# A change to a kernel

A Trainium2 kernel in raw Bass. Each change is traced through the code before it is run; then its result is given, and at the end why.

## The inputs

From the reference program:

~~~python
D_MODEL = 1024
BATCH = 1
SEQ = 512
DEPTH = 1
DEC_BATCH = 1
DEC_SEQ = 64
PAST_LEN = 1024
CHUNK = 64
D_MIX = D_MODEL
D_POOL = D_MIX // 2
POOL_WINDOWS = (2, 4, 8, 16)
N_POOL_GROUPS = len(POOL_WINDOWS)
POOL_GROUP_W = D_POOL // N_POOL_GROUPS
POOL_HIST = max(POOL_WINDOWS) - 1
D_FOX = D_MIX - D_POOL
FOX_HEADS = 8
FOX_HEAD_DIM = D_FOX // FOX_HEADS
Q_BLOCK = 128
N_MEM = 256
MEM_HEADS = 4
MEM_HEAD_DIM = D_MODEL // MEM_HEADS
D_FF = ((8 * D_MODEL // 3 + 127) // 128) * 128
CONV_W = 3
D_IN = D_POOL + 3 * D_FOX + FOX_HEADS
FORGET_BIAS = 3.0
EPS = 1e-6
kernel_name = 'hybrid_pool_fox_stream_encoder_step'
_drawn_inputs = setup_inputs
def setup_inputs(seed: int = 0) -> dict:
    key = jax.random.key(seed)
    ks = jax.random.split(key, 32)
    f32 = jnp.float32
    nrm = lambda k, shape, s: jax.random.normal(k, shape, f32) * s
    inp = {
        'x_prompt': nrm(ks[0], (BATCH, SEQ, D_MODEL), 1.0),
        'x_sample': nrm(ks[1], (DEC_BATCH, DEC_SEQ, D_MODEL), 1.0),
        'cache_fox_k': nrm(ks[2], (DEPTH, DEC_BATCH, PAST_LEN, FOX_HEADS, FOX_HEAD_DIM), 1.0),
        'cache_fox_v': nrm(ks[3], (DEPTH, DEC_BATCH, PAST_LEN, FOX_HEADS, FOX_HEAD_DIM), 1.0),
        'cache_fox_logf': jax.nn.log_sigmoid(FORGET_BIAS + nrm(ks[4], (DEPTH, DEC_BATCH, PAST_LEN, FOX_HEADS), 1.0)),
        'state_pool': nrm(ks[5], (DEPTH, DEC_BATCH, POOL_HIST, D_POOL), 1.0),
        'state_ffn_conv': nrm(ks[6], (DEPTH, DEC_BATCH, CONV_W - 1, D_FF), 1.0),
        'cache_mem_k': nrm(ks[7], (DEPTH, DEC_BATCH, N_MEM, MEM_HEADS, MEM_HEAD_DIM), 1.0),
        'cache_mem_v': nrm(ks[8], (DEPTH, DEC_BATCH, N_MEM, MEM_HEADS, MEM_HEAD_DIM), 1.0),
        'mem_prompt': nrm(ks[9], (BATCH, N_MEM, D_MODEL), 1.0),
        'g_mix': 1.0 + nrm(ks[10], (DEPTH, D_MODEL), 0.05),
        'w_in': nrm(ks[11], (DEPTH, D_MODEL, D_IN), D_MODEL ** -0.5),
        'b_f': FORGET_BIAS + nrm(ks[12], (DEPTH, FOX_HEADS), 0.5),
        'w_pool': nrm(ks[13], (DEPTH, N_POOL_GROUPS, POOL_GROUP_W, POOL_GROUP_W), POOL_GROUP_W ** -0.5),
        'pool_scale': 1.0 + nrm(ks[14], (DEPTH, D_POOL), 0.1),
        'w_o': nrm(ks[15], (DEPTH, D_MIX, D_MODEL), D_MIX ** -0.5),
        'g_xq': 1.0 + nrm(ks[16], (DEPTH, D_MODEL), 0.05),
        'g_mkv': 1.0 + nrm(ks[17], (DEPTH, D_MODEL), 0.05),
        'w_mq': nrm(ks[18], (DEPTH, D_MODEL, D_MODEL), D_MODEL ** -0.5),
        'w_mk': nrm(ks[19], (DEPTH, D_MODEL, D_MODEL), D_MODEL ** -0.5),
        'w_mv': nrm(ks[20], (DEPTH, D_MODEL, D_MODEL), D_MODEL ** -0.5),
        'w_mo': nrm(ks[21], (DEPTH, D_MODEL, D_MODEL), D_MODEL ** -0.5),
        'g_ffn': 1.0 + nrm(ks[22], (DEPTH, D_MODEL), 0.05),
        'w_up': nrm(ks[23], (DEPTH, D_MODEL, 2 * D_FF), D_MODEL ** -0.5),
        'conv_w': nrm(ks[24], (DEPTH, CONV_W, D_FF), CONV_W ** -0.5),
        'conv_b': nrm(ks[25], (DEPTH, D_FF), 0.01),
        'w_down': nrm(ks[26], (DEPTH, D_FF, D_MODEL), D_FF ** -0.5),
        'g_final': 1.0 + nrm(ks[27], (D_MODEL,), 0.05),
    }
    return inp
def setup_inputs(seed=0):
    import zlib
    import numpy as np
    out = dict(_drawn_inputs(seed))
    spreads = {}
    factors = {'cache_fox_logf': 3.535, 'g_xq': 8.0, 'conv_b': 8.0}
    for name, (base, spread) in spreads.items():
        noise = np.random.default_rng([zlib.crc32(name.encode()), seed]).standard_normal(out[name].shape)
        drawn = base * np.exp(spread * noise) if base else spread * noise
        out[name] = __import__('jax').numpy.asarray(drawn.astype(out[name].dtype))
    for name, factor in factors.items():
        out[name] = (out[name] * factor).astype(out[name].dtype)
    return out
~~~

## The kernel

This version passes the check below. Parts that the changes do not touch are left out, as marked.

~~~python
from contextlib import ExitStack
import concourse.bass as bass
from concourse import mybir
from concourse.alu_op_type import AluOpType as ALU
ACT = mybir.ActivationFunctionType
F32 = mybir.dt.float32
F32R = mybir.dt.float32r
X = mybir.AxisListType.X
P = 128
EPS = 1e-6
MASKED = -1e30
DMA_SCRATCH = 3072
class Tally:
    def __init__(self, sem):
        self.sem, self.now = sem, 0
# ... lines 16 to 18 left out
def build(nc, a, o):
    TP, D = a["x_prompt"].shape[1:]
    TS = a["x_sample"].shape[1]
    T = TP + TS
    H = T // 2
    KT = D // P
    PAST, HEADS, DH = a["cache_fox_k"].shape[2:]
    DFOX = HEADS * DH
    PAIRS = HEADS // 2
    NHIST, DPOOL = a["state_pool"].shape[2:]
    GROUPS = DPOOL // P
# ... lines 30 to 33 left out
    NT = TP // P
    CT = PAST // P
# ... lines 36 to 38 left out
    D_IN = DPOOL + 3 * DFOX + HEADS
# ... lines 40 to 76 left out
    with ctx:
        slab_bytes = (nc.sbuf_bytes_remaining - 96) // 32 * 32
        slab_at = (nc.sbuf_base + 31) // 32 * 32
        ctx.enter_context(nc.sbuf_tensor("slab", [P, slab_bytes // 4], F32))
        at = {}
        here = [0]
        def place(name, shape, dtype=F32):
# ... lines 84 to 89 left out
            return nc.alloc_sbuf_tensor_at(name, shape, dtype, offset=slab_at + at[name])
        w_raw = [place(f"w_raw{s}", [P, D]) for s in range(2)]
# ... lines 92 to 97 left out
        ident = place("ident", [P, P])
        causal = place("causal", [P, P])
        causal_s = place("causal_s", [P, DH])
# ... lines 101 to 110 stand in the diff
        inv_rms = place("inv_rms", [P, T])
        logf = place("logf", [HEADS, T])
# ... lines 113 to 118 stand in the diff
        decay_s = place("decay_s", [P, KEYS])
        prob_s = place("prob_s", [P, KEYS])
        assert here[0] <= at["b_lo"] + 4 * GROUPS * T
# ... lines 122 to 126 left out
        assert here[0] <= at["b_hi"] + 4 * GROUPS * T
        here[0] = phase
        v_both = place("v_both", [P, NT, HEADS, 2, DH], F32R)
        own_both = place("own_both", [TS, HEADS, 2, DH], F32R)
# ... lines 131 to 148 left out
        x_tok = place("x_tok", [P, NT + 1, D])
# ... lines 150 to 162 left out
        wf_raw = place("wf_raw", [P, KT, HEADS])
        wf_hi = place("wf_hi", [P, KT, P], F32R)
        wf_both = place("wf_both", [P, KT, P], F32R)
        cl_tok = place("cl_tok", [P, CT, HEADS])
        rows_in = place("rows_in", [P, 3, P])
# ... lines 168 to 280 left out
        y_total = place("y_total", [P, T])
        assert here[0] <= slab_bytes
        ps = [ctx.enter_context(nc.psum_tensor(f"ps{n}", [P, 2, 512], F32)) for n in range(4)]
        ACC, SC, OB = ps[0:2], ps[2], ps[3]
        TB = [ps[1][:, 0], ps[1][:, 1]]
        def sem(name):
            return ctx.enter_context(nc.semaphore(name))
        weight_landed = [sem("weight_landed0"), sem("weight_landed1")]
# ... lines 289 to 295 stand in the diff
        consts_ready, masks_ready, masks_split = sem("consts_ready"), sem("masks_ready"), sem("masks_split")
        x_squared, x_rms, x_scale = sem("x_squared"), sem("x_rms"), sem("x_scale")
        weight_first_landed, weight_first_hi, weight_first_lo = (
            sem("weight_first_landed"), sem("weight_first_hi"), sem("weight_first_lo"))
# ... lines 300 to 303 left out
        hs_turned, hs_gained, h_turned, h_hi_ready, h_lo_ready = (
            sem("hs_turned"), sem("hs_gained"), sem("h_turned"), sem("h_hi_ready"), sem("h_lo_ready"))
# ... lines 306 to 334 left out
        sum_ready, mean_done, root_done, rms_ready = sem("sum_ready"), sem("mean_done"), sem("root_done"), sem("rms_ready")
# ... lines 336 to 354 left out
        conv_tok_ready = sem("conv_tok_ready")
        y_turned, y_by_act, y_by_dve = sem("y_turned"), sem("y_by_act"), sem("y_by_dve")
# ... lines 357 to 367 left out
        def project(slot, x_hi, x_lo, acc, feature_tiles, total, ready=None, late=1, first=0, last=None):
            last = total - 1 if last is None else last
            for k in feature_tiles:
# ... lines 371 to 373 left out
                for w, x in ((w_hi, x_hi), (w_hi, x_lo), (w_lo, x_hi)):
                    for h in range(2):
                        mm = nc.tensor.matmul(acc[:, h, 0:H], w[slot][:, c], x[:, k, h * H:h * H + H],
                                              start=(k == first and w is w_hi and x is x_hi),
                                              stop=(k == last and w is w_lo))
            if feature_tiles[-1] == last:
                mm.then_inc(weight_used, 1)
# ... lines 381 to 386 left out
        def round_weights(eng, n, slot, late=False):
# ... lines 388 to 391 left out
            nc.scalar.activation(w_hi[slot][:], w_raw[slot][:], ACT.Copy).then_inc(weight_hi_ready, 1)
# ... lines 393 to 450 left out
        def query_pieces(q, acc, half):
            at_p = Q_AT[1] + half * H
            first = [(q[0:DH, half * H:half * H + H], acc[0:DH, half, 0:H])]
# ... lines 454 to 480 left out
        w_in = a["w_in"][0]
        cols_k = "(k p) c -> p k c"
# ... lines 483 to 505 left out
        def turn_bank(k):
            return (SC[:, 1], OB[:, 0])[k % 2]
# ... lines 508 to 511 left out
        def take_turns(eng, copy, which):
            for n in which:
# ... lines 514 to 521 left out
                else:
                    for t in range(NT + 1):
                        r = P if t < NT else TS
                        ins = copy(gate_tok[0:r, t, :], bank[0:r, t * HEADS:t * HEADS + HEADS])
# ... lines 526 to 536 left out
            return x[:, 2 * m:2 * m + 2, 0:TP]
        def sample_values():
            return OB[:].rearrange("p b (f c t) -> p (b f) c t", f=MH, c=2)
# ... lines 540 to 548 stand in the diff
            return y_total[:] if m == 0 else y_squares[:, m % 2, :]
        def y_half(t, h):
            return y_tok[0:token_rows(t), t, h * 4 * P:(h + 1) * 4 * P]
        LAST_DOWN = KT * (len(CHUNKS) - 1)
        X_SQUARED, SUMS = NT + 1, 2 * (KT + 1)
# ... lines 554 to 598 left out
        BLOCK_STEPS = {0: [("last mix", 2)], 1: [("whole low", 2)], 2: [("mixed low", 2)], 3: [("whole", 3)],
                       4: [("first mix", 3), ("last mix", 3)], 6: [("whole low", 3)], 7: [("mixed low", 3)]}
        @block.sync
# ... lines 602 to 615 stand in the diff
            sp.dma_start(hist_tok[0:NHIST, :], a["state_pool"][0, 0]).then_inc(more_rows_landed, 16)
            def load(n, slot, source, shape=None):
                if not isinstance(n, int) or n >= 2:
                    sp.wait_ge(weight_lo_ready, n - 1)
                dst = w_raw[slot][:]
                if shape is not None:
                    dst = dst[:, 0:shape[0] * shape[1]].rearrange("p (k c) -> p k c", k=shape[0])
                sp.dma_start(dst, source).then_inc(weight_landed[slot], 16)
            for n in range(2, 4):
                load(W_V + n, n % 2, w_in[2 * n * P:2 * n * P + 2 * P, v_cols].rearrange(cols_k, p=P), (2, DFOX))
            for j in range(PAIRS):
                for c in range(2):
                    at_col = DPOOL + c * DFOX + j * P
                    load(W_QK + 2 * j + c, c, w_in[:, at_col:at_col + P].rearrange(cols_k, p=P), (KT, P))
                if j == 0:
                    sp.wait_ge(x_kept, KT + 1)
                    sp.dma_start(x_dram, x_keep[:].rearrange("p k t -> p (k t)")).then_inc(x_saved, 16)
# ... lines 633 to 636 left out
            sp.wait_ge(x_saved, 16)
            sp.wait_ge(pv_done, N_ENTRIES)
            sp.dma_start(x_t[:].rearrange("p k t -> p (k t)"), x_dram).then_inc(x_saved, 16)
# ... lines 640 to 644 left out
            def raw_tile(r):
                kind, k, i = SLOTS[FIRST_OF_RAW[r]][0:3]
                f0, nf = CHUNKS[k]
                if r >= 2:
                    sp.wait_ge(slot_lo_ready, FIRST_OF_RAW[r - 1])
                if kind == "up":
                    for half in range(2):
                        col = half * DFF + (f0 + i) * P
                        sp.dma_start(tile_raw[r % 2][:, :, half * P:half * P + P],
                                     a["w_up"][0][:, col:col + P].rearrange(cols_k, p=P)).then_inc(raw_landed[r % 2], 16)
                else:
                    source = a["w_down"][0, f0 * P:(f0 + nf) * P, 2 * i * P:2 * (i + 1) * P].rearrange(cols_k, p=P)
                    sp.dma_start(tile_raw[r % 2][:, 0:nf, :], source).then_inc(raw_landed[r % 2], 16)
            by_columns(W_O + 2, a["w_o"][0], off=(2 * P, 3 * P), rounds=KT // 2 - 1)
            for i in range(2 * KT):
                w = (a["w_mk"][0] if i < KT else a["w_mv"][0])[i % KT * P:i % KT * P + P, :]
                if i == 4:
                    sp.wait_ge(weight_used, W_O + KT)
                elif i != 5:
                    sp.wait_ge(weight_lo_ready, W_MK + i - (1 if i < 4 else 3))
                raw, landed, _ = memory_raw(i)
                sp.dma_start(raw[:], w).then_inc(landed, 16)
# ... lines 667 to 669 left out
            raw_tile(0)
            by_columns(w_all - 2, a["w_up"][0], off=((PLAIN - 1) * P, DFF + (PLAIN - 1) * P), step=P, rounds=1)
            sp.wait_ge(weight_lo_ready, w_all)
# ... lines 673 to 680 stand in the diff
            sp.wait_ge(v_stored, 16)
            N_STORED = 1 + 2 + 2 + 2 + 2 + 2
            sp.wait_ge(stored, 16 * N_STORED)
        @block.gpsimd
        def _(pool):
# ... lines 686 to 689 left out
            def small(dst, src):
                pool.dma_start(dst, src).then_inc(small_landed, 16)
            nc.gpsimd.memset(eps[:], EPS).then_inc(early_ready, 1)
            nc.gpsimd.memset(stat[:], 1.0).then_inc(early_ready, 1)
            after(nc.gpsimd.memset(ident[:], 0.0))
            nc.gpsimd.affine_select(out=ident[:], in_=ident[:], compare_op=ALU.not_equal, fill=1.0, base=0,
                                    pattern=[[-1, P]], channel_multiplier=1).then_inc(early_ready, 1)
            n = KT
# ... lines 698 to 715 stand in the diff
            nc.gpsimd.affine_select(out=causal[:], in_=causal[:], compare_op=ALU.is_ge, fill=MASKED, base=0,
# ... lines 717 to 722 stand in the diff
            pool.dma_start(o["fox_v_prompt"][0, 0].rearrange("(t p) h d -> p t (h d)", p=P), v_out[:, 0:NT, :]).then_inc(v_stored, 16)
            pool.wait_ge(v_copied, NT + 1)
            pool.dma_start(o["fox_v_sample"][0, 0].rearrange("t h d -> t (h d)"), v_out[0:TS, NT, :]).then_inc(stored, 16)
# ... lines 726 to 733 left out
            def expand_decay(j, h):
# ... lines 735 to 741 left out
                nc.gpsimd.tensor_tensor(last, last, causal[:], ALU.add).then_inc(decay_ready[h], 1)
# ... lines 743 to 763 left out
            def mask_sample(j):
                pool.wait_ge(decay_s_landed, 32 * (j + 1))
                pool.wait_ge(masks_split, 2)
                nc.gpsimd.tensor_tensor(decay_s[:, PAST:KEYS], decay_s[:, PAST:KEYS], causal_s[:],
                                        ALU.add).then_inc(decay_s_ready, 1)
# ... lines 769 to 861 left out
            pool.wait_ge(conv_tok_ready, 1)
# ... lines 863 to 865 left out
        def _(act):
# ... lines 867 to 870 left out
            def copy(out, x, scale=1.0):
                return nc.scalar.activation(out, x, ACT.Copy, scale=scale)
            act.wait_ge(early_ready, 2)
# ... lines 874 to 882 stand in the diff
                act.wait_ge(h_turned, k + 1)
                copy(a_hi[:, k, 0:TP], turn_bank(k), g_mix[:, k:k + 1]).then_inc(h_hi_ready, 1)
            def keep(k):
                act.wait_ge(h_lo_ready, k + 1)
                copy(x_keep[:, k, 0:TP], turn_bank(k)).then_inc(x_kept, 1)
            def normed_high(k):
# ... lines 889 to 897 stand in the diff
            copy(w_hi[0][:, 0:DFOX], w_raw[0][:, 0:DFOX]).then_inc(weight_first_hi, 1)
# ... lines 899 to 914 stand in the diff
            turned_hi(3)
            round_weights(act, 2, 0)
            keep(3)
            turned_hi(4)
            keep(4)
# ... lines 920 to 923 left out
            keep(5)
# ... lines 925 to 927 left out
            keep(6)
            act.wait_ge(consts_ready, 10)
            act.wait_ge(small_landed, 48)
            copy(wf_hi[:, :, 0:HEADS], wf_raw[:]).then_inc(wf_hi_ready, 1)
# ... lines 932 to 947 left out
            nc.scalar.activation(z_abs[:], z_abs[:], ACT.Ln, bias=one[0:HEADS]).then_inc(gate_act, 1)
# ... lines 949 to 1020 left out
            for s in range(STEPS):
# ... lines 1022 to 1046 left out
                if pair_after(s) is not None:
                    j_o = pair_after(s)
                    act.wait_ge(o_free, OUTPUTS * (j_o + 1))
                    copy(b_hi[:, GROUPS + j_o, :], o_sum[j_o % 2][:]).then_inc(o_hi_ready, 1)
# ... lines 1051 to 1057 left out
            def pool_result(n):
                g = U_ORDER[n]
                act.wait_ge(pool_done, n + 1)
                copy(by_half(b_hi[:, g, :]), halves(pool_bank(n)), pool_scale[:, g:g + 1]).then_inc(pool_hi_ready, 1)
# ... lines 1062 to 1087 left out
            def residual_steps(w0, first, sums):
                with act.Fori(0, KT // 2) as i:
                    for c in range(2):
                        k = i * 2 + c
                        round_weights(act, k + (w0 + 2), c, late=w0 == W_MO)
                        act.wait_ge(gained_ready, k + (first + 1))
                        copy(a_hi[:, bass.ds(k, 1), :].rearrange("p k t -> p (k t)"),
                             gained[:]).then_inc(act_hi_ready, 1)
                        act.wait_ge(sum_ready, k + sums)
                        nc.scalar.activation(squares[:], x_t[:, bass.ds(k, 1), :].rearrange("p k t -> p (k t)"),
                                             ACT.Square).then_inc(squared, 1)
            def root(n, bank):
                act.wait_ge(mean_done, n)
                nc.scalar.activation(by_half(inv_rms[:]), bank[:, :, 0:H], ACT.Sqrt, bias=eps[:]).then_inc(root_done, 1)
# ... lines 1102 to 1135 left out
            for t in range(MT):
                copy(mv_hi[:, 0, t, :].rearrange("p (b c) -> p b c", b=2), ACC[t][:], stat[:, 20 + t:21 + t]).then_inc(kv_hi, 1)
# ... lines 1138 to 1148 left out
            def exponentials_of(s):
# ... lines 1150 to 1153 left out
                for q in range(4):
                    ins = nc.scalar.activation(mp[0:r, s % 2, q, :], memory_scores(s)[0:r, q // 2, q % 2 * MEM:q % 2 * MEM + MEM], ACT.Exp,
                                               bias=mem_stat[0:r, s % 2, 4 + q:5 + q], accum_out=mem_stat[0:r, s % 2, 8 + q:9 + q])
# ... lines 1157 to 1262 left out
            for g, (kind, k, e, q, _, _) in enumerate(SLOTS):
# ... lines 1264 to 1284 left out
                if kind == "down" and f0 + nf == NF:
                    if (e, q) == (1, 0):
                        nc.scalar.activation(stat[:, 62:63], stat[:, 61:62], ACT.Sqrt)
                    for m in SQUARES_AT.get((e, q), ()):
                        act.wait_ge(down_taken, LAST_DOWN + m + 1)
                        if m >= 3:
                            act.wait_ge(sum_ready, SUMS + m - 2)
                        nc.scalar.activation(y_squared(m), x_t[:, m, :], ACT.Square).then_inc(x_squared, 1)
                        copy(y_gained[:, m, :], x_t[:, m, :], g_final[:, m:m + 1]).then_inc(y_by_act, 1)
                    if (e, q) == (2, 0):
                        act.wait_ge(y_turned, 1)
                        copy(conv_tok[:], ps[2][0:4 * NF, 0, 0:P]).then_inc(conv_tok_ready, 1)
# ... lines 1297 to 1310 stand in the diff
            add, mult, sub = ALU.add, ALU.mult, ALU.subtract
            def after(ins):
                link.inc(ins)
                dve.wait_ge(dve_link, link.now)
            bank = OB[:, 1]
            def turned_lo(k):
                dve.wait_ge(h_hi_ready, k + 1)
                scaled_minus(a_lo[:, k, 0:TP], turn_bank(k), g_mix[:, k:k + 1], f32(a_hi[:, k, 0:TP])).then_inc(h_lo_ready, 1)
# ... lines 1319 to 1331 left out
            minus(w_lo[0][:, 0:DFOX], w_raw[0][:, 0:DFOX], f32(w_hi[0][:, 0:DFOX])).then_inc(weight_first_lo, 1)
# ... lines 1333 to 1337 left out
            minus(w_lo[0][:, DFOX:2 * DFOX], w_raw[0][:, DFOX:2 * DFOX], f32(w_hi[0][:, DFOX:2 * DFOX])).then_inc(weight_lo_ready, 1)
# ... lines 1339 to 1343 left out
            dve.wait_ge(masks_ready, 1)
            for h in range(2):
                r = slice(h * DH, h * DH + DH)
# ... lines 1347 to 1352 stand in the diff
            nc.vector.tensor_copy(u_all[:, :, NHIST + TP:U_S],
                                  bank[:, 256:256 + 16 * GROUPS].rearrange("p (g t) -> p g t", t=16)[:, :, 0:NHIST]).then_inc(cols_ready, 1)
            dve.wait_ge(x_rms, 1)
            nc.vector.reciprocal(stat[:, 48:48 + NT + 1], stat[:, 8:8 + NT + 1]).then_inc(x_scale, 1)
# ... lines 1357 to 1383 left out
            nc.vector.tensor_copy(wf_both[:, :, 0:HEADS], f32(wf_hi[:, :, 0:HEADS])).then_inc(wf_ready, 1)
# ... lines 1385 to 1394 left out
            nc.vector.tensor_tensor(vs_sum[:], vs_sum[:], SC[0:TS, 0], add).then_inc(vs_ready, 1)
# ... lines 1396 to 1402 left out
            nc.vector.tensor_copy(by_half(z[:]), OB[GATE_LO:GATE_LO + HEADS, :, 0:H]).then_inc(gate_low, 1)
            dve.wait_ge(gate_low, 1)
            nc.vector.scalar_tensor_tensor(by_half(z[:]), OB[0:HEADS, :, 0:H], b_f[:], by_half(z[:]), add,
                                           add).then_inc(gate_dve, 1)
# ... lines 1407 to 1416 left out
            nc.vector.tensor_copy(log_s[:, 0:PAST].rearrange("h (b t) -> h b t", b=2), SC[0:HEADS]).then_inc(gate_dve, 1)
# ... lines 1418 to 1485 left out
            for s in range(STEPS):
# ... lines 1487 to 1489 left out
                if s < N_ENTRIES:
# ... lines 1491 to 1500 left out
                    if e < 2 * NT:
# ... lines 1502 to 1505 left out
                        nc.vector.tensor_tensor_reduce(
                            prob_p[:, prompt_slot(s), 0:w], SC[:, s % 2, 0:w],
                            decay_p[:, e // NT, RUN[e % NT]:RUN[e % NT] + e % NT + 1, :].rearrange("p c q -> p (c q)"),
                            -1.0, 3e38, add, ALU.min, fox_stat[:, s, 0:1]).then_inc(scores_taken, 1)
                    else:
# ... lines 1511 to 1516 left out
                        nc.vector.tensor_tensor_reduce(
                            prob_s[:, c * 512:c * 512 + w], SC[:, s % 2, 0:w], decay_s[:, c * 512:c * 512 + w],
                            -1.0, 3e38, add, ALU.min, fox_stat[:, s, 0:1]).then_inc(scores_taken, 1)
# ... lines 1520 to 1524 left out
                if 0 <= g < N_ENTRIES and ends_output(g):
                    dve.wait_ge(exp_done, probs_done(g))
                    c = slice(g - len(tiles_of(g)) + 1, g + 1)
                    nc.vector.reciprocal(fox_stat[:, c, 2], fox_stat[:, c, 1]).then_inc(inverse_ready, 1)
# ... lines 1529 to 1539 left out
                if out is not None:
# ... lines 1541 to 1548 left out
                    nc.vector.tensor_tensor(upper, x, bank[0:DH, :, 0], add).then_inc(o_part, 1)
                    dve.wait_ge(o_part, 2 * n + 1)
                    nc.vector.tensor_tensor(x, upper, bank[DH:P, :, 1], add).then_inc(o_part, 1)
# ... lines 1552 to 1559 left out
                if pair_after(s) == PAIRS - 1:
                    dve.wait_ge(o_hi_ready, PAIRS)
                    minus(b_lo[:, GROUPS + PAIRS - 1, :], o_sum[(PAIRS - 1) % 2][:],
                          f32(b_hi[:, GROUPS + PAIRS - 1, :])).then_inc(o_low_last, 1)
# ... lines 1564 to 1604 left out
            def residual_steps(w0, first, gain, lo, hi):
                nc.vector.memset(square_sum[:], 0.0).then_inc(sum_ready, 1)
# ... lines 1607 to 1683 left out
            def attended_lo(m):
                if m == SAMPLE:
# ... lines 1686 to 1688 left out
                    nc.vector.tensor_tensor(mo_sample[:], mo_sample[:], sample_values()[:, :, 0, :], add).then_inc(mo_sample_ready, 1)
# ... lines 1690 to 1729 left out
            def slot_sum(g):
# ... lines 1731 to 1744 left out
                nc.vector.tensor_tensor(sum_rows(name), x, y, add).then_inc(row_sums, 1)
# ... lines 1746 to 1750 left out
            def second_tap(f):
                dve.wait_ge(conv_first, f + 1)
                nc.vector.scalar_tensor_tensor(conv_b[:, 2:TE], gate[:, 1:TE - 1], conv_par[:, 1, f:f + 1], conv_a[:, 2:TE],
                                               mult, add).then_inc(conv_ready, 1)
            def third_tap(f):
                dve.wait_ge(conv_ready, 2 * f + 1)
                nc.vector.scalar_tensor_tensor(conv_a[:, 2:TE], gate[:, 0:TE - 2], conv_par[:, 0, f:f + 1], conv_b[:, 2:TE],
                                               mult, add).then_inc(conv_ready, 1)
# ... lines 1759 to 1859 left out
            for g, (kind, k, e, q, _, _) in enumerate(SLOTS):
# ... lines 1861 to 1863 left out
                if kind == "up":
# ... lines 1865 to 1869 left out
                    if q == 3:
# ... lines 1871 to 1873 left out
                        nc.vector.tensor_tensor(gate[:, 2:2 + H], snap[0][:], up_bank(k, e, 2), add).then_inc(up_taken, 1)
# ... lines 1875 to 1877 left out
                    if q == 4:
                        dve.wait_ge(slot_used, g + 1)
                        dve.wait_ge(snapped, 3 * n + 2)
                        nc.vector.tensor_tensor(up_b[:, H:T], snap[1][:], up_bank(k, e, 0), add).then_inc(up_taken, 1)
                    if q == 5:
# ... lines 1883 to 1886 left out
                        nc.vector.tensor_tensor(gate[:, GAP + 2:TE], snap[2][:, TP - H:H], bank[:, TP - H:H], add).then_inc(up_taken, 1)
# ... lines 1888 to 1895 left out
                else:
                    slot_sum(g + AHEAD + 1)
                    if f0 + nf == NF and (e, q) in SUMS_AT:
                        m = SUMS_AT[e, q]
                        dve.wait_ge(x_squared, X_SQUARED + m + 1)
                        if m > 1:
                            dve.wait_ge(sum_ready, SUMS + m - 1)
                        nc.vector.tensor_tensor(y_total[:], y_total[:], y_squared(m), add).then_inc(sum_ready, 1)
# ... lines 1904 to 1906 left out
                    if SLOTS[g][5][2] == "1":
# ... lines 1908 to 1910 left out
                        nc.vector.tensor_tensor(x, x, halves(down_acc(k, i)), add).then_inc(down_taken, 1)
                    for what, m in BLOCK_STEPS.get(g, ()):
# ... lines 1913 to 1915 left out
                        if what == "first mix":
# ... lines 1917 to 1920 left out
                            whole_low(m)
                        if what == "mixed low":
                            mixed_low_of(m)
# ... lines 1924 to 1937 stand in the diff
            pe.wait_ge(early_ready, 3)
            pe.wait_ge(g_mix_landed, 16)
# ... lines 1940 to 1945 stand in the diff
                    ins = turn(turn_bank(k)[:, t * P:t * P + P], x_tok[:, t, k * P:k * P + P], ident[:])
                ins.then_inc(h_turned, 1)
            def scale_turn(t0, t1, r):
                for t in range(t0, t1):
                    ins = turn(bank[:, (t - t0) * P:(t - t0) * P + r], stat[0:r, 48 + t:49 + t].to_broadcast([r, P]),
                               ident[0:r, 0:r])
                ins.then_inc(scale_turned, 1)
            def values(k):
# ... lines 1954 to 1959 left out
                c = slice(sub * DFOX, sub * DFOX + DFOX)
                for t in range(NT):
                    b = ACC[t // 2][:, t % 2]
                    for x, w in ((0, w_hi), (0, w_lo), (1, w_hi)):
                        ins = mm(b, flat_a[x][:, k * T + t * P:k * T + t * P + P], w[n % 2][:, c],
                                 start=(k == 0 and x == 0 and w is w_hi), stop=(k == KT - 1 and x == 1))
                pe.wait_ge(hs_lo_ready, 1)
                pe.wait_ge(x_kept, 1)
                for w in (w_hi, w_lo):
                    ins = mm(SC[:, 0], xs_both[:, k, :], w[n % 2][:, c], start=(k == 0 and w is w_hi),
# ... lines 1970 to 1982 stand in the diff
            for k in range(KT):
                values(k)
                if k == 1:
# ... lines 1986 to 1992 stand in the diff
                        ins = turn(bank[:, 256 + 16 * g:256 + 16 * g + NHIST], hist_tok[0:NHIST, g * P:g * P + P],
                                   ident[0:NHIST, 0:NHIST])
                    ins.then_inc(cols_turned, 1)
# ... lines 1996 to 1999 left out
                if k + 2 < KT:
                    h_turn(k + 2)
# ... lines 2002 to 2193 left out
            def mean(n, value, bank):
                pe.wait_ge(sum_ready, value)
# ... lines 2196 to 2361 left out
            for c in range(2):
                pe.wait_ge(weight_lo_ready, W_UP + c + 1)
                pe.wait_ge(acc_free, A_UP + c - 1)
                for f in range(KT):
                    if c == 0:
                        pe.wait_ge(sum_ready, KT + 2 + f + 1)
# ... lines 2368 to 2371 left out
            def up_product(g, k, e, q):
                _, x, b = PRODUCTS[q]
                first = q in (0, 1, 3)
# ... lines 2375 to 2391 left out
            for g, (kind, k, e, q, _, _) in enumerate(SLOTS):
# ... lines 2393 to 2411 left out
                else:
# ... lines 2413 to 2423 left out
                    if f0 + nf == NF and (e, q) == (1, 0):
                        pe.wait_ge(up_taken, 4 * up_pair(k, nf))
                        pe.wait_ge(edges_copied, 2 * NF)
                        turn(ps[2][0:4 * NF, 0, 0:P], a_last[:].rearrange("p s f -> p (s f)"), ident[:]).then_inc(y_turned, 1)
# ... lines 2428 to 2434 left out
            def turn_gained(t, tiles):
                r = token_rows(t)
# ... lines 2437 to 2459 stand in the diff
        'cache_mem_k', 'cache_mem_v', 'mem_prompt', 'g_mix', 'w_in', 'b_f', 'w_pool', 'pool_scale', 'w_o',
        'g_xq', 'g_mkv', 'w_mq', 'w_mk', 'w_mv', 'w_mo', 'g_ffn', 'w_up', 'conv_w', 'conv_b', 'w_down', 'g_final']
def declare(nc, shapes):
    a = {n: nc.dram_tensor(f"in_{n}", shapes[n], F32, kind="ExternalInput").ap() for n in _INS}
    depth, batch, _, heads, dh = shapes['cache_fox_k']
    _, tp, d = shapes['x_prompt']
    ts = shapes['x_sample'][1]
# ... lines 2467 to 2487 left out
~~~

## The check

Each version is built for the chip and then run in the instruction-level simulator with its race detector on. The run must end, and the outputs must be finite and agree with the reference within bounds. A version can fail by a data race, a semaphore race, a deadlock, NaN or inf, wrong values, a read of memory that it has not written, or a refusal by the build. The simulator fills memory that was never written with NaN and refuses most reads of bytes that still belong to an earlier tile.

## Change 1, to the kernel above

~~~diff
--- before.py
+++ after.py
@@ -101,10 +101,10 @@
         mean_w = place("mean_w", [P, P])
         eps = place("eps", [P, 1])
         one = place("one", [P, 1])
-        NG = 5 * KT + GROUPS
+        NG = 4 * KT + GROUPS
         gains = place("gains", [P, NG])
         g_mix, g_xq, g_mkv, g_ffn = (gains[:, KT * k:KT * k + KT] for k in range(4))
-        pool_scale, g_final = gains[:, 4 * KT:4 * KT + GROUPS], gains[:, 4 * KT + GROUPS:NG]
+        pool_scale = gains[:, 4 * KT:NG]
         conv_par = place("conv_par", [P, 4, NF])
         conv_hist = place("conv_hist", [P, 2, NF])
         b_f = place("b_f", [HEADS, 1])
@@ -113,6 +113,7 @@
         a_last = place("a_last", [P, 4, NF])
         early_count = place("early_count", [P, 16])
         stat = place("stat", [P, 64])
+        g_final = stat[:, 24:24 + KT]
         mem_stat = place("mem_stat", [P, 2, 16])
         phase = here[0]
         here[0] = at["b_lo"]
@@ -289,7 +290,7 @@
         weight_hi_ready, weight_lo_ready, weight_used = sem("weight_hi_ready"), sem("weight_lo_ready"), sem("weight_used")
         acc_free = sem("acc_free")
         half_done, half_hi_ready, half_free = sem("half_done"), sem("half_hi_ready"), sem("half_free")
-        x_landed = [sem(f"x_landed{t}") for t in range(NT + 1)]
+        x_landed = [sem(f"x_landed{c}") for c in range(KT // 2 + 1)]
         g_mix_landed = sem("g_mix_landed")
         rows_landed, more_rows_landed, small_landed = sem("rows_landed"), sem("more_rows_landed"), sem("small_landed")
         early_ready = sem("early_ready")
@@ -540,9 +541,11 @@
         def sums_of(n):
             return (sum_c, sum_d) if n == 1 else (sum_a, sum_b)
         def final_bank(t):
-            return ps[(t + 2) % 4]
+            return ps[(2, 0, 1, 3, 2)[t]]
         def mean_column(t):
-            return ps[1][:, 0, t:t + 1]
+            return ps[3][:, 1, t:t + 1]
+        def y_count(t, first, others):
+            return first if t == 0 else others + t
         def token_rows(t):
             return P if t < NT else TS
         def y_squared(m):
@@ -602,14 +605,18 @@
         def _(sp):
             sp.dma_start(rows_in[0:KT, 0, :], a["g_mix"][0].rearrange("(k p) -> k p", p=P)).then_inc(g_mix_landed, 16)
             v_cols = slice(DPOOL + 2 * DFOX, DPOOL + 3 * DFOX)
-            for t in range(NT + 1):
-                x = a["x_prompt"][0, t * P:t * P + P, :] if t < NT else a["x_sample"][0]
-                sp.dma_start(x_tok[0:x.shape[0], t, :], x).then_inc(x_landed[t], 16)
-                if t == NT - 1:
-                    sp.dma_start(w_raw[0][:, 0:DFOX], w_in[0:P, v_cols]).then_inc(weight_first_landed, 16)
+            def prompt_columns(c):
+                d = slice(2 * c * P, 2 * (c + 1) * P)
+                sp.dma_start(x_tok[:, 0:NT, d], a["x_prompt"][0, 0:TP, d].rearrange("(t p) d -> p t d", p=P)).then_inc(x_landed[c], 16)
+            prompt_columns(0)
+            sp.dma_start(w_raw[0][:, 0:DFOX], w_in[0:P, v_cols]).then_inc(weight_first_landed, 16)
+            sp.dma_start(x_tok[0:TS, NT, :], a["x_sample"][0]).then_inc(x_landed[KT // 2], 16)
             sp.dma_start(w_raw[0][:, DFOX:2 * DFOX], w_in[P:2 * P, v_cols]).then_inc(weight_landed[0], 16)
+            prompt_columns(1)
             sp.dma_start(w_raw[1][:].rearrange("p (k c) -> p k c", k=2),
                          w_in[2 * P:4 * P, v_cols].rearrange(cols_k, p=P)).then_inc(weight_landed[1], 16)
+            prompt_columns(2)
+            prompt_columns(3)
             sp.dma_start(rows_in[0:3 * NF, 1, :], a["conv_w"][0].rearrange("j (f p) -> (j f) p", p=P)).then_inc(more_rows_landed, 16)
             sp.dma_start(rows_in[3 * NF:4 * NF, 1, :], a["conv_b"][0].rearrange("(f p) -> f p", p=P)).then_inc(more_rows_landed, 16)
             sp.dma_start(rows_in[0:2 * NF, 2, :], a["state_ffn_conv"][0, 0].rearrange("s (f p) -> (s f) p", p=P)).then_inc(more_rows_landed, 16)
@@ -673,8 +680,8 @@
             for r in range(1, raws):
                 raw_tile(r)
             for t in range(NT + 1):
-                sp.wait_ge(y_by_act, KT + 2 + t + 1)
-                sp.wait_ge(y_by_dve, 2 + t + 1)
+                sp.wait_ge(y_by_act, y_count(t, 10, 12))
+                sp.wait_ge(y_by_dve, y_count(t, 3, 4))
                 y = o["y_prompt"][0, t * P:t * P + P, :] if t < NT else o["y_sample"][0]
                 sp.dma_start(y, y_tok[0:y.shape[0], t, :]).then_inc(y_stored, 16)
             sp.wait_ge(y_stored, 16 * (NT + 1))
@@ -698,18 +705,14 @@
             for name in ("g_xq", "g_mkv", "g_ffn"):
                 pool.dma_start(rows_in[n:n + KT, 0, :], a[name][0].rearrange("(k p) -> k p", p=P)).then_inc(rows_landed, 16)
                 n += KT
-            pool.dma_start(rows_in[n:n + GROUPS, 0, :], a["pool_scale"][0].rearrange("(k p) -> k p", p=P)).then_inc(rows_landed, 16)
-            pool.dma_start(rows_in[n + GROUPS:NG, 0, :], a["g_final"].rearrange("(k p) -> k p", p=P)).then_inc(rows_landed, 16)
+            pool.dma_start(rows_in[n:NG, 0, :], a["pool_scale"][0].rearrange("(k p) -> k p", p=P)).then_inc(rows_landed, 16)
+            pool.dma_start(rows_in[NG:NG + KT, 0, :], a["g_final"].rearrange("(k p) -> k p", p=P)).then_inc(rows_landed, 16)
             nc.gpsimd.memset(one[:], 1.0).then_inc(consts_ready, 1)
             nc.gpsimd.memset(mean_w[:], 1.0 / D).then_inc(consts_ready, 1)
             for x in flat_a + flat_b:
                 nc.gpsimd.memset(f32(x[:, KT * T:]), 0.0).then_inc(consts_ready, 1)
             for x in (wf_hi, wf_both):
                 nc.gpsimd.memset(f32(x[:]), 0.0).then_inc(consts_ready, 1)
-            pool.wait_ge(x_landed[NT - 1], 16)
-            small(wf_raw[:], w_in[:, D_IN - HEADS:D_IN].rearrange(cols_k, p=P))
-            small(b_f[:], a["b_f"][0].rearrange("(h x) -> h x", x=1))
-            small(cl_tok[:], a["cache_fox_logf"][0, 0].rearrange("(c p) h -> p c h", p=P))
             for x in (q_hi, q_lo):
                 nc.gpsimd.memset(f32(x[:]), 0.0).then_inc(consts_ready, 1)
             after(nc.gpsimd.memset(causal[:], 0.0))
@@ -717,6 +720,10 @@
                                     pattern=[[-1, P]], channel_multiplier=1).then_inc(masks_ready, 1)
             for t in range(16):
                 nc.gpsimd.memset(early_count[:, t:t + 1], 1.0 / (t + 1))
+            pool.wait_ge(x_landed[KT // 2 - 1], 16)
+            small(wf_raw[:], w_in[:, D_IN - HEADS:D_IN].rearrange(cols_k, p=P))
+            small(b_f[:], a["b_f"][0].rearrange("(h x) -> h x", x=1))
+            small(cl_tok[:], a["cache_fox_logf"][0, 0].rearrange("(c p) h -> p c h", p=P))
             pool.wait_ge(cols_turned, 2)
             nc.gpsimd.memset(u_all[:, :, 0:NHIST], 0.0).then_inc(masks_ready, 1)
             pool.wait_ge(v_copied, NT)
@@ -874,9 +881,13 @@
             nc.scalar.activation(stat[:, 60:61], stat[:, 61:62], ACT.Sqrt)
             def squares_of(t):
                 r = P if t < NT else TS
-                act.wait_ge(x_landed[t], 16)
-                if t > 0:
-                    act.wait_ge(x_squared, t)
+                if t == NT:
+                    act.wait_ge(x_landed[KT // 2], 16)
+                else:
+                    if t == 0:
+                        for c in range(KT // 2):
+                            act.wait_ge(x_landed[c], 16)
+                    act.wait_ge(x_squared, t + 1)
                 nc.scalar.activation(square[0:r, :], x_tok[0:r, t, :], ACT.Square,
                                      accum_out=stat[0:r, t:t + 1]).then_inc(x_squared, 1)
             def turned_hi(k):
@@ -889,9 +900,6 @@
                 act.wait_ge(weight_used, k // 2 + 1)
                 act.wait_ge(normed_made, k + 1)
                 copy(a_hi[:, k, :], normed[:, k % 2, :]).then_inc(normed_hi, 1)
-            squares_of(0)
-            squares_of(1)
-            squares_of(2)
             act.wait_ge(cols_ready, 1)
             turned_hi(0)
             act.wait_ge(weight_first_landed, 16)
@@ -899,16 +907,19 @@
             turned_hi(1)
             act.wait_ge(weight_landed[0], 16)
             copy(w_hi[0][:, DFOX:2 * DFOX], w_raw[0][:, DFOX:2 * DFOX]).then_inc(weight_hi_ready, 1)
+            squares_of(NT)
             act.wait_ge(hs_gained, 1)
             copy(xs_both[:, :, 0:TS], x_gained_s[:]).then_inc(hs_hi_ready, 1)
             copy(x_keep[:, :, TP:T], SC[:, 0].rearrange("p (k t) -> p k t", k=KT)).then_inc(x_kept, 1)
             keep(0)
             keep(1)
             round_weights(act, 1, 1)
+            squares_of(0)
             turned_hi(2)
+            squares_of(1)
+            keep(2)
+            squares_of(2)
             squares_of(3)
-            keep(2)
-            squares_of(NT)
             act.wait_ge(x_squared, NT + 1)
             nc.scalar.activation(stat[:, 8:8 + NT + 1], stat[:, 0:NT + 1], ACT.Sqrt, bias=eps[:],
                                  scale=1.0 / D).then_inc(x_rms, 1)
@@ -1297,14 +1308,19 @@
             act.wait_ge(down_taken, LAST_DOWN + KT)
             copy(y_gained[:, KT - 1, :], x_t[:, KT - 1, :], g_final[:, KT - 1:KT]).then_inc(y_by_act, 1)
             act.wait_ge(y_turned, 2)
-            nc.scalar.activation(stat[:, 48:48 + NT], ps[1][:, 0, 0:NT], ACT.Sqrt, bias=eps[:]).then_inc(y_by_act, 1)
+            nc.scalar.activation(stat[:, 48:49], mean_column(0), ACT.Sqrt, bias=eps[:]).then_inc(y_by_act, 1)
+            def first_half(t):
+                act.wait_ge(y_turned, t + 4)
+                copy(y_half(t, 0), final_bank(t)[0:token_rows(t), 0], stat[0:token_rows(t), 56 + t:57 + t]).then_inc(y_by_act, 1)
+            act.wait_ge(y_by_dve, 2)
+            first_half(0)
+            act.wait_ge(y_turned, 3)
+            nc.scalar.activation(stat[:, 49:48 + NT], ps[3][:, 1, 1:NT], ACT.Sqrt, bias=eps[:]).then_inc(y_by_act, 1)
             nc.scalar.activation(stat[0:TS, 48 + NT:49 + NT], mean_column(NT)[0:TS], ACT.Sqrt,
                                  bias=eps[0:TS]).then_inc(y_by_act, 1)
-            act.wait_ge(y_by_dve, 2)
-            for t in range(NT + 1):
-                r = token_rows(t)
-                act.wait_ge(y_turned, t + 3)
-                copy(y_half(t, 0), final_bank(t)[0:r, 0], stat[0:r, 56 + t:57 + t]).then_inc(y_by_act, 1)
+            act.wait_ge(y_by_dve, 4)
+            for t in range(1, NT + 1):
+                first_half(t)
         @block.vector
         def _(dve):
             link = Tally(dve_link)
@@ -1347,6 +1363,7 @@
                 nc.vector.tensor_copy(causal_s[r, :], causal[r, r]).then_inc(masks_split, 1)
             dve.wait_ge(cols_turned, 2)
             nc.vector.tensor_copy(gains[:, KT:NG], bank[:, KT:NG])
+            nc.vector.tensor_copy(g_final, bank[:, NG:NG + KT])
             nc.vector.tensor_copy(conv_par[:].rearrange("p j f -> p (j f)"), bank[:, 64:64 + 4 * NF]).then_inc(cols_ready, 1)
             nc.vector.tensor_copy(conv_hist[:].rearrange("p s f -> p (s f)"), bank[:, 192:192 + 2 * NF]).then_inc(cols_ready, 1)
             dve.wait_ge(masks_ready, 2)
@@ -1924,14 +1941,20 @@
             dve.wait_ge(down_taken, LAST_DOWN + KT)
             dve.wait_ge(sum_ready, SUMS + KT - 3)
             nc.vector.tensor_tensor(y_squared(KT - 1), x_t[:, KT - 1, :], x_t[:, KT - 1, :], mult).then_inc(y_by_dve, 1)
-            dve.wait_ge(y_by_act, KT + 2)
-            nc.vector.reciprocal(stat[:, 56:57 + NT], stat[:, 48:49 + NT]).then_inc(y_by_dve, 1)
-            dve.wait_ge(y_by_dve, 2)
-            for t in range(NT + 1):
+            dve.wait_ge(y_by_act, 9)
+            nc.vector.reciprocal(stat[:, 56:57], stat[:, 48:49]).then_inc(y_by_dve, 1)
+            def second_half(t):
                 r = token_rows(t)
-                dve.wait_ge(y_turned, t + 3)
+                dve.wait_ge(y_turned, t + 4)
                 nc.vector.tensor_scalar(y_half(t, 1), final_bank(t)[0:r, 1], stat[0:r, 56 + t:57 + t], None,
                                         mult).then_inc(y_by_dve, 1)
+            dve.wait_ge(y_by_dve, 2)
+            second_half(0)
+            dve.wait_ge(y_by_act, 12)
+            nc.vector.reciprocal(stat[:, 57:57 + NT], stat[:, 49:49 + NT]).then_inc(y_by_dve, 1)
+            dve.wait_ge(y_by_dve, 4)
+            for t in range(1, NT + 1):
+                second_half(t)
         @block.tensor
         def _(pe):
             mm, turn = nc.tensor.matmul, nc.tensor.transpose
@@ -1940,6 +1963,8 @@
             bank = OB[:, 1]
             turn(bank[:, 0:KT], rows_in[0:KT, 0, :], ident[0:KT, 0:KT]).then_inc(cols_turned, 1)
             def h_turn(k):
+                if k % 2 == 0:
+                    pe.wait_ge(x_landed[k // 2], 16)
                 if k >= 2:
                     pe.wait_ge(x_kept, k)
                 for t in range(NT):
@@ -1970,13 +1995,9 @@
                              stop=(k == KT - 1 and w is w_lo))
                 if sub == 1:
                     ins.then_inc(weight_used, 1)
-            for t in range(NT):
-                pe.wait_ge(x_landed[t], 16)
-                for k in range(2):
-                    ins = turn(turn_bank(k)[:, t * P:t * P + P], x_tok[:, t, k * P:k * P + P], ident[:])
-                    if t == NT - 1:
-                        ins.then_inc(h_turned, 1)
-            pe.wait_ge(x_landed[NT], 16)
+            h_turn(0)
+            h_turn(1)
+            pe.wait_ge(x_landed[KT // 2], 16)
             for k in range(KT):
                 ins = turn(SC[:, 0][:, k * TS:k * TS + TS], x_tok[0:TS, NT, k * P:k * P + P], ident[0:TS, 0:TS])
             ins.then_inc(hs_turned, 1)
@@ -1986,7 +2007,7 @@
                     pe.wait_ge(rows_landed, 16 * 5)
                     pe.wait_ge(more_rows_landed, 16 * 4)
                     pe.wait_ge(cols_ready, 1)
-                    turn(bank[:, 0:NG], rows_in[0:NG, 0, :], ident[0:NG, 0:NG])
+                    turn(bank[:, 0:NG + KT], rows_in[0:NG + KT, 0, :], ident[0:NG + KT, 0:NG + KT])
                     turn(bank[:, 64:64 + 4 * NF], rows_in[0:4 * NF, 1, :], ident[0:4 * NF, 0:4 * NF])
                     turn(bank[:, 192:192 + 2 * NF], rows_in[0:2 * NF, 2, :], ident[0:2 * NF, 0:2 * NF])
                     for g in range(GROUPS):
@@ -2437,23 +2458,27 @@
                 for m in tiles:
                     ins = turn(final_bank(t)[0:r, m // 4, m % 4 * P:m % 4 * P + P], y_gained[:, m, t * P:t * P + r], ident[:])
                 return ins
+            def mean_product(t, x, first):
+                r = token_rows(t)
+                return mm(mean_column(t)[0:r], x[:, t * P:t * P + r], mean_w[:, 0:1], start=(first and t == 0),
+                          stop=(t == NT and not first), skip_group_check=(t > 0 or not first))
+            pe.wait_ge(sum_ready, SUMS + KT - 2)
+            pe.wait_ge(conv_tok_ready, 1)
+            for t in range(NT + 1):
+                mean_product(t, y_total, True)
             pe.wait_ge(y_by_act, KT - 1)
-            pe.wait_ge(conv_tok_ready, 1)
-            for t in range(3):
-                turn_gained(t, range(KT - 1))
-            pe.wait_ge(sum_ready, SUMS + KT - 2)
+            turn_gained(0, range(KT - 1))
             pe.wait_ge(y_by_dve, 1)
-            for t in range(NT + 1):
-                r = token_rows(t)
-                mm(mean_column(t)[0:r], y_total[:, t * P:t * P + r], mean_w[:, 0:1], start=True, stop=False)
-                ins = mm(mean_column(t)[0:r], y_squared(KT - 1)[:, t * P:t * P + r], mean_w[:, 0:1], start=False, stop=True)
+            mean_product(0, y_squared(KT - 1), False).then_inc(y_turned, 1)
+            for t in range(1, NT + 1):
+                ins = mean_product(t, y_squared(KT - 1), False)
             ins.then_inc(y_turned, 1)
             pe.wait_ge(y_by_act, KT)
-            for t in range(3):
-                turn_gained(t, (KT - 1,)).then_inc(y_turned, 1)
-            pe.wait_ge(y_by_act, KT + 2)
+            turn_gained(0, (KT - 1,)).then_inc(y_turned, 1)
+            turn_gained(1, range(KT)).then_inc(y_turned, 1)
+            turn_gained(2, range(KT)).then_inc(y_turned, 1)
+            pe.wait_ge(y_by_act, 12)
             turn_gained(3, range(KT)).then_inc(y_turned, 1)
-            pe.wait_ge(y_by_act, KT + 3)
             pe.wait_ge(y_by_dve, 3)
             turn_gained(NT, range(KT)).then_inc(y_turned, 1)
 _INS = ['x_prompt', 'x_sample', 'cache_fox_k', 'cache_fox_v', 'cache_fox_logf', 'state_pool', 'state_ffn_conv',
~~~

### Trace

1. Hunks in order.
   - `gains` shrinks to 36 columns; `g_final` becomes `stat[:, 24:32]`.
   - `x_landed` is indexed by column pair.
   - `final_bank` becomes ps 2,0,1,3,2; `mean_column(t)` moves to `ps[3][:, 1, t]`; `y_count` is new.
   - Sync: x loads are split by columns, and the store waits change.
   - Pool: `rows_in` slices change; the `small` loads move later.
   - ACT: `squares_of` is reordered with new waits; final roots and `first_half` are split.
   - DVE: adds a `g_final` copy; final reciprocals and `second_half` are split.
   - PE: `h_turn` gains a wait and replaces the first loop; the turn is over `NG + KT`; `mean_product` is new and the final order changes.

2. Sizes: KT = 8, NT = 4, GROUPS = 4, TS = 64. `x_landed` has 8//2 + 1 = 5 semaphores: 0..3 for column pairs, 4 for the sample. Each gets one DMA of 16, and every visible waiter asks for 16. The destination `x_tok[:, 0:NT, d]` is [128, 4, 256], and so is the rearranged source.

3. Does any turn read columns that have not landed? `h_turn(k)` waits `x_landed[k // 2]` at even k: k=0 on 0, k=2 on 1, k=6 on 3. Odd k follows its even partner on PE and reads the same 256 columns. The sample turn waits `x_landed[4]`. `h_turned` still rises once per k, through `ins.then_inc(h_turned, 1)`.

4. ACT squares: `squares_of(NT)` raises `x_squared` to 1. Tile 0 waits for all four pairs and for 1; tile 1 waits 2, tile 2 waits 3, tile 3 waits 4; the root waits 5. The shared `square` buffer is therefore rewritten only after the previous completion. The sync DMAs before `rows_in` carry no waits, so these waits cannot cycle. ACT needs `hs_gained` between them, and PE reaches the sample turns without needing squares.

5. Gains: n reaches 32. `rows_in[32:36]` gets `pool_scale` and `rows_in[36:44]` gets `g_final`; five increments match `16 * 5`. The turn covers 44 columns, below column 64. DVE copies 8..35 to `gains` and 36..43 to `stat[:, 24:32]`. The pool memset of `stat` precedes this through `early_ready`, PE and `cols_turned` 2. Printed uses of `stat` are 0..4, 8..12, 20..21, 48..52, 56..62. Uses in omitted lines cannot be judged.

6. Moved pool loads: `small_landed` 48 is still met by three DMAs, and their wait `x_landed[3]` depends only on sync. The `consts_ready` increments before them do not change in number.

7. Final counts.
   - `y_turned`: 1 conv, 2 mean 0, 3 other means, 4..8 tiles 0..4. `first_half(t)` and `second_half(t)` wait t + 4, which matches.
   - `y_by_act`: 8 after the gained copies, 9 root 0, 10 first half 0, 11 and 12 roots, 12 + t afterwards.
   - `y_by_dve`: 1 square, 2 reciprocal, 3 second half 0, 4 reciprocal, 4 + t afterwards.
   - The stores wait 10/3 for t=0, 13/5 for t=1, 16/8 for t=4. All match.

8. Is there a cycle? ACT tile 0 needs `y_turned` 4, and PE gives that after `y_by_act` 8. PE waits for 12 before tile 3; ACT reaches 12 after `y_turned` 3, tile 0's half and the two roots. DVE gives 2 from `y_by_act` 9 and 4 from 12. PE's last tile needs `y_by_dve` 3, already produced after `y_turned` 4. No cycle.

9. Written bits in the mean bank. `mean_product(0, y_total, True)` has start set with r = 128, so it clears `ps[3]` bank 1 on all four quadrants. Tiles 1..4 write columns 1..4 without start: bits are clear, so they overwrite. The second products find their bits set and add. The Trainium skill's page "PSUM — Partial Sum Buffer" describes this idiom with disjoint columns. Sums are right. The absent stop on column 0 does not matter to hardware, since `last_mm` behaves as 0x0.

10. Bank reuse. The first mean product waits `SUMS + 6`, which needs `x_squared` for m = 6 and hence `down_taken` LAST_DOWN + 7. The old code turned tile 1 into both halves of ps[3] under the same down count, so the eighth tile's accumulator was not pending there. ps[1] is now written only by tile 2 after `y_by_act` 8, which follows `down_taken` LAST_DOWN + 8. Tile 3 into ps[3] waits 12, after both column roots. Tile 4 into ps[2] waits for both halves of tile 0 to have been read.

11. Who touches `ps[3]` bank 1 once mean 0 is signalled? PE issues
    `mean_product(0, y_squared(KT - 1), False).then_inc(y_turned, 1)` and directly after it
    `for t in range(1, NT + 1): ins = mean_product(t, y_squared(KT - 1), False)`.
    No wait stands between. ACT does `act.wait_ge(y_turned, 2)` and then `nc.scalar.activation(stat[:, 48:49], mean_column(0), ACT.Sqrt, ...)`. Its input is `ps[3][:, 1, 0:1]`, on 128 partitions. PE's four writes go to `ps[3][:, 1, 1:5]`, t=1..3 on all four quadrants and t=4 on two.

12. Is anything ordering those? ACT's read needs only increment 2. PE's next wait is `pe.wait_ge(y_by_act, KT)`, after the four products, and value 8 comes before the root (9). ACT waits for `y_turned` 3 only after the column-0 root and `first_half(0)`. So read and writes are unordered. Bytes are disjoint, but the bank and the quadrants are the same, and the Trainium skill's PSUM page says that a different address in the same bank and quadrant still collides, as an error with wrong data read.

13. Does the later pair collide too? Roots of columns 1..4 come after `y_turned` 3, the last mean product, and PE's next ps[3] write waits 12. Clean. `first_half` and `second_half` use separate banks of a tile. The printed start of the kernel keeps same-bank accesses apart even between readers: `keep(k)` waits `h_lo_ready` before rereading the bank that DVE read.

14. Weighing: start-up, gains, counts and sums hold on the printed lines. One remaining open point is unseen use of `stat` 24..31. The one fault found is the root of column 0 on ACT, unordered against PE's products for tiles 1..4 in `ps[3]` bank 1. The forecast is a PSUM bank conflict at the first root of the final norm, reported as a race.

Verdict before the run: it fails with a data race (chance of passing: 14 in 100).

### Result

The version failed with a data race.

~~~text
PsumBankConflict: PSUM bank conflict (core 0): Activation READ(ps3) and the earlier PE WRITE(ps3) both use PSUM bank 7, partitions 0-31, and nothing orders them: the earlier instruction is PE instruction #5909 and engine Activation is only synchronized with PE instructions through #5908.
Prior Instruction I-11193 :  PE Matmult out=[dt.float32@ps3_set+513:[[1024, 128], [1, 1]]] in=[dt.float32@mean_w_62_set:[[128, 128], [1, 1]], dt.float32@y_squares_187_set+704:[[1152, 128], [1, 128]]] start_tensor_calc=False stop_tensor_calc=False tile_size=(128, 128) tile_position=(0, 0) 
Current Instruction I-2627 : ACT Activation wait:S[y_turned]>=2 out=[dt.float32@stat_73_set+48:[[64, 128], [1, 1]]] in=[dt.float32@ps3_set+512:[[1024, 128], [1, 1]], dt.float32@eps_63_set:[[1, 128], [1, 1]], 1, 0] func=ActivationFunctionType.Sqrt  update:S[y_by_act]++1
~~~

## Trying a fix

Steps 11 and 12 found it. Bank 7 is `ps[3][:, 1]`: `ps3_set+512` is the column-0 root, `ps3_set+513` with `y_squares_187_set+704` is tile 1's second product, PE #5909, one past ordered #5908. Column 0 needs another bank; that keeps its early root.

~~~diff
--- before.py
+++ after.py
@@ -544,5 +544,5 @@
             return ps[(2, 0, 1, 3, 2)[t]]
         def mean_column(t):
-            return ps[3][:, 1, t:t + 1]
+            return ps[3][:, min(t, 1), t:t + 1]
         def y_count(t, first, others):
             return first if t == 0 else others + t
@@ -2461,6 +2461,6 @@
             def mean_product(t, x, first):
                 r = token_rows(t)
-                return mm(mean_column(t)[0:r], x[:, t * P:t * P + r], mean_w[:, 0:1], start=(first and t == 0),
-                          stop=(t == NT and not first), skip_group_check=(t > 0 or not first))
+                return mm(mean_column(t)[0:r], x[:, t * P:t * P + r], mean_w[:, 0:1], start=(first and t < 2),
+                          stop=not first, skip_group_check=(t > 1))
             pe.wait_ge(sum_ready, SUMS + KT - 2)
             pe.wait_ge(conv_tok_ready, 1)
~~~

The early root reads bank 6 while PE writes bank 7; PE returns to bank 6 only for tile 3, after `y_by_act` 12. Tile 1's start clears bank 7 for columns 1 to 4, and no semaphore count changes. Bank 6 takes its first product under the down count that covered both halves before. Risks are that bank's left-out readers, group checking of the interleaved columns, and unseen users of `stat` 24 to 31. These weigh less than the closed conflict. Chance of passing: 80 in 100.

The patched version passed the check.

The run confirms that the conflict is gone and that no second fault follows; it was not run on a chip. The patch cures the fault: ACT's early root reads a bank that PE leaves alone until tile 3's turns. No wait is added and the early first products stay, so it gives up only a second bank. The changed stop and group-check flags were not tested alone. No other printed place needs the same mend.

## Why change 1 failed

The deciding rule is that two engines need an order on one bank and quadrant even at different addresses. It stands in the Trainium skill's page "PSUM — Partial Sum Buffer". By that page an overlap on a chip raises `PSUM_COLLISION` and mostly gives wrong read data. Before the change all five means lay in `ps[1][:, 0]`, and PE signalled once, after the last product, before ACT read any.

The trace in hindsight. The forecast was right, and steps 11 and 12 decided it. Step 6 is wrong in one sentence that did not matter here: the two `consts_ready` increments of the `q_hi` and `q_lo` memsets came after the `small` loads and now come before them, so the number before the loads grows by two and only the total is unchanged.

Step 5 left uses of `stat[:, 24:32]` in omitted lines open. Step 10 judged the reuse of `ps[3]` from the old code's wait, without the accumulator lines. The failing run settles neither. The patched version still keeps `g_final` there and starts its first mean products in `ps[3]`, now in both halves, after the same two waits, and its run passed the check.

To carry over. When one completion signal over several matmuls is split so that a reader can start early, check whether the matmuls after the early signal write the same PSUM bank and quadrants that the reader reads, even in other columns.
